# Order and number of the seven-product steps in the layer-1 token feed-forward output, with a slot for the extra row sums

A Trainium2 kernel in Tile, reviewed for correctness before it was run.

## The reference

~~~python
import jax, jax.numpy as jnp
from jax import lax
import numpy as np
D_MODEL = 2048
BATCH = 1
SEQ = 256
DEPTH = 2
N_MIXERS = 4
EPS = 1e-6
CHUNK = 64
RET_HEADS = 8
RET_DK = D_MODEL // RET_HEADS
RET_DV = 2 * RET_DK
RET_IN = 2 * RET_HEADS * RET_DK + 2 * RET_HEADS * RET_DV
ROPE_BASE = 10000.0
CONV_WIDTH = 3
GLA_HEADS = 4
GLA_DK = D_MODEL // 2 // GLA_HEADS
GLA_DV = D_MODEL // GLA_HEADS
GLA_GATE_RANK = 16
GLA_GATE_TAU = 16.0
GLA_IN = 2 * GLA_HEADS * GLA_DK + 2 * GLA_HEADS * GLA_DV + GLA_GATE_RANK
POOL_WINDOWS = (2, 4, 8, 16)
POOL_GROUPS = len(POOL_WINDOWS)
POOL_GROUP = D_MODEL // POOL_GROUPS
D_FF = -(-8 * D_MODEL // (3 * 256)) * 256
N_RET = (DEPTH + 3) // N_MIXERS
N_CONV = (DEPTH + 2) // N_MIXERS
N_GLA = (DEPTH + 1) // N_MIXERS
N_POOL = DEPTH // N_MIXERS
kernel_name = "interleaved_hybrid_ret_conv_gla_pool_adaln"
def rms_norm(x, gain=None):
    xf = x.astype(jnp.float32)
    y = xf * lax.rsqrt(jnp.mean(xf * xf, axis=-1, keepdims=True) + EPS)
    if gain is not None:
        y = y * gain.astype(jnp.float32)
    return y
def rope(t, cos, sin):
    t = t.astype(jnp.float32)
    half = t.shape[-1] // 2
    t1, t2 = t[..., :half], t[..., half:]
    return jnp.concatenate([t1 * cos - t2 * sin, t2 * cos + t1 * sin], axis=-1)
def chunked_gated_linear_attention(q, k, v, log_a):
    B, H, S, dk = q.shape
    dv = v.shape[-1]
    n = S // CHUNK
    def to_chunks(t):
        t = t.astype(jnp.float32)
        return t.reshape(t.shape[0], t.shape[1], n, CHUNK, t.shape[-1]).transpose(2, 0, 1, 3, 4)
    qc, kc, vc, gc = to_chunks(q), to_chunks(k), to_chunks(v), to_chunks(log_a)
    causal = jnp.tril(jnp.ones((CHUNK, CHUNK), dtype=bool))
    def step(state, inp):
        qi, ki, vi, gi = inp
        b = jnp.cumsum(gi, axis=-2)
        b_last = b[..., -1:, :]
        q_dec = qi * jnp.exp(b)
        k_dec = ki * jnp.exp(-b)
        scores = jnp.where(causal, jnp.einsum('bhid,bhjd->bhij', q_dec, k_dec), 0.0)
        o = jnp.einsum('bhij,bhjv->bhiv', scores, vi) + jnp.einsum('bhid,bhdv->bhiv', q_dec, state)
        k_carry = ki * jnp.exp(b_last - b)
        state = jnp.exp(b_last)[..., 0, :, None] * state + jnp.einsum('bhjd,bhjv->bhdv', k_carry, vi)
        return state, o
    state0 = jnp.zeros((B, H, dk, dv), jnp.float32)
    _, o = lax.scan(step, state0, (qc, kc, vc, gc))
    return o.transpose(1, 2, 0, 3, 4).reshape(B, H, S, dv)
def split_heads(t, n_heads):
    B, S, W = t.shape
    return t.reshape(B, S, n_heads, W // n_heads).transpose(0, 2, 1, 3)
def merge_heads(t):
    B, H, S, d = t.shape
    return t.transpose(0, 2, 1, 3).reshape(B, S, H * d)
def retention_mixer(h, cos, sin, w_in, w_out):
    B, S, _ = h.shape
    qk_w, v_w = RET_HEADS * RET_DK, RET_HEADS * RET_DV
    q, k, v, g = jnp.split(h @ w_in, [qk_w, 2 * qk_w, 2 * qk_w + v_w], axis=-1)
    q = rope(split_heads(q, RET_HEADS), cos, sin)
    k = rope(split_heads(k, RET_HEADS), cos, sin) * (RET_DK ** -0.5)
    v = split_heads(v, RET_HEADS)
    log_gamma = jnp.log1p(-jnp.exp2(-5.0 - jnp.arange(RET_HEADS, dtype=jnp.float32)))
    log_a = jnp.broadcast_to(log_gamma[None, :, None, None], (1, RET_HEADS, S, 1))
    o = rms_norm(chunked_gated_linear_attention(q, k, v, log_a))
    o = merge_heads(o).astype(h.dtype)
    return ((jax.nn.silu(g) * o) @ w_out).astype(h.dtype)
def short_conv_mixer(h, w_in, conv_w, w_out):
    S = h.shape[1]
    b_gate, c_gate, u = jnp.split(h @ w_in, 3, axis=-1)
    u = c_gate * u
    up = jnp.pad(u, ((0, 0), (CONV_WIDTH - 1, 0), (0, 0)))
    y = sum(conv_w[j] * up[:, j:j + S] for j in range(CONV_WIDTH))
    return ((b_gate * y) @ w_out).astype(h.dtype)
def gla_mixer(h, w_in, w_gate_up, b_gate, w_out):
    qk_w, v_w = GLA_HEADS * GLA_DK, GLA_HEADS * GLA_DV
    q, k, v, g, z = jnp.split(h @ w_in, [qk_w, 2 * qk_w, 2 * qk_w + v_w, 2 * qk_w + 2 * v_w], axis=-1)
    log_a = jax.nn.log_sigmoid((z @ w_gate_up + b_gate).astype(jnp.float32)) / GLA_GATE_TAU
    q = split_heads(q, GLA_HEADS).astype(jnp.float32) * (GLA_DK ** -0.5)
    o = chunked_gated_linear_attention(q, split_heads(k, GLA_HEADS), split_heads(v, GLA_HEADS),
                                       split_heads(log_a, GLA_HEADS))
    o = merge_heads(rms_norm(o)).astype(h.dtype)
    return ((jax.nn.silu(g) * o) @ w_out).astype(h.dtype)
def pool_mixer(h, w_group, scale):
    B, S, D = h.shape
    hf = h.astype(jnp.float32).reshape(B, S, POOL_GROUPS, POOL_GROUP)
    cs = jnp.concatenate([jnp.zeros((B, 1, POOL_GROUPS, POOL_GROUP), jnp.float32),
                          jnp.cumsum(hf, axis=1)], axis=1)
    t = jnp.arange(S)
    pooled = []
    for gi, win in enumerate(POOL_WINDOWS):
        start = jnp.maximum(t + 1 - win, 0)
        total = cs[:, 1:, gi] - cs[:, start, gi]
        count = (t + 1 - start).astype(jnp.float32)
        pooled.append(total / count[None, :, None])
    mixed = jnp.stack(pooled, axis=2) - hf
    y = jnp.einsum('bsgp,gpq->bsgq', mixed, w_group.astype(jnp.float32)).reshape(B, S, D)
    return (y * scale).astype(h.dtype)
def swiglu(h, w_in, w_out):
    a, b = jnp.split(h @ w_in, 2, axis=-1)
    return (jax.nn.silu(a) * b) @ w_out
def _normal(key, shape, scale):
    return jax.random.normal(key, shape, jnp.float32) * scale
def setup_inputs(seed: int = 0) -> dict:
    key = jax.random.key(seed)
    ks = jax.random.split(key, 20)
    D = D_MODEL
    return {
        "x": _normal(ks[0], (BATCH, SEQ, D), 1.0),
        "c": _normal(ks[1], (BATCH, D), 1.0),
        "positions": jnp.broadcast_to(jnp.arange(SEQ, dtype=jnp.int32), (BATCH, SEQ)),
        "w_mod": _normal(ks[2], (DEPTH, D, 6 * D), 0.5 * D ** -0.5),
        "b_mod": _normal(ks[3], (DEPTH, 6 * D), 0.02),
        "norm1_g": 1.0 + _normal(ks[4], (DEPTH, D), 0.02),
        "norm2_g": 1.0 + _normal(ks[5], (DEPTH, D), 0.02),
        "ret_w_in": _normal(ks[6], (N_RET, D, RET_IN), D ** -0.5),
        "ret_w_out": _normal(ks[7], (N_RET, RET_HEADS * RET_DV, D), (RET_HEADS * RET_DV) ** -0.5),
        "conv_w_in": _normal(ks[8], (N_CONV, D, 3 * D), D ** -0.5),
        "conv_w": _normal(ks[9], (N_CONV, CONV_WIDTH, D), CONV_WIDTH ** -0.5),
        "conv_w_out": _normal(ks[10], (N_CONV, D, D), D ** -0.5),
        "gla_w_in": _normal(ks[11], (N_GLA, D, GLA_IN), D ** -0.5),
        "gla_w_gate_up": _normal(ks[12], (N_GLA, GLA_GATE_RANK, GLA_HEADS * GLA_DK), GLA_GATE_RANK ** -0.5),
        "gla_b_gate": _normal(ks[13], (N_GLA, GLA_HEADS * GLA_DK), 0.02),
        "gla_w_out": _normal(ks[14], (N_GLA, GLA_HEADS * GLA_DV, D), (GLA_HEADS * GLA_DV) ** -0.5),
        "pool_w": _normal(ks[15], (N_POOL, POOL_GROUPS, POOL_GROUP, POOL_GROUP), POOL_GROUP ** -0.5),
        "pool_scale": 1.0 + _normal(ks[16], (N_POOL, D), 0.1),
        "ffn_w_in": _normal(ks[17], (DEPTH, D, 2 * D_FF), D ** -0.5),
        "ffn_w_out": _normal(ks[18], (DEPTH, D_FF, D), D_FF ** -0.5),
        "final_g": 1.0 + _normal(ks[19], (D,), 0.02),
    }
def reference(x, c, positions, w_mod, b_mod, norm1_g, norm2_g, ret_w_in, ret_w_out,
              conv_w_in, conv_w, conv_w_out, gla_w_in, gla_w_gate_up, gla_b_gate, gla_w_out,
              pool_w, pool_scale, ffn_w_in, ffn_w_out, final_g):
    half = RET_DK // 2
    inv_freq = jnp.power(ROPE_BASE, -jnp.linspace(0.0, 1.0, half, dtype=jnp.float32))
    ang = positions.astype(jnp.float32)[:, None, :, None] * inv_freq
    cos, sin = jnp.cos(ang), jnp.sin(ang)
    c_act = jax.nn.silu(c)
    for i in range(DEPTH):
        mod = (c_act @ w_mod[i] + b_mod[i])[:, None, :]
        sh1, sc1, g1, sh2, sc2, g2 = jnp.split(mod, 6, axis=-1)
        h = (rms_norm(x, norm1_g[i]) * (1.0 + sc1) + sh1).astype(x.dtype)
        m, j = i % N_MIXERS, i // N_MIXERS
        if m == 0:
            y = retention_mixer(h, cos, sin, ret_w_in[j], ret_w_out[j])
        elif m == 1:
            y = short_conv_mixer(h, conv_w_in[j], conv_w[j], conv_w_out[j])
        elif m == 2:
            y = gla_mixer(h, gla_w_in[j], gla_w_gate_up[j], gla_b_gate[j], gla_w_out[j])
        else:
            y = pool_mixer(h, pool_w[j], pool_scale[j])
        x = (x + g1 * y).astype(x.dtype)
        h = (rms_norm(x, norm2_g[i]) * (1.0 + sc2) + sh2).astype(x.dtype)
        x = (x + g2 * swiglu(h, ffn_w_in[i], ffn_w_out[i])).astype(x.dtype)
    return rms_norm(x, final_g).astype(x.dtype)
_drawn_inputs = setup_inputs
def setup_inputs(seed=0):
    import zlib
    import numpy as np
    out = dict(_drawn_inputs(seed))
    spreads = {}
    factors = {'norm1_g': 3.43, 'norm2_g': 6.381, 'final_g': 2.92}
    for name, (base, spread) in spreads.items():
        noise = np.random.default_rng([zlib.crc32(name.encode()), seed]).standard_normal(out[name].shape)
        drawn = base * np.exp(spread * noise) if base else spread * noise
        out[name] = __import__('jax').numpy.asarray(drawn.astype(out[name].dtype))
    for name, factor in factors.items():
        out[name] = (out[name] * factor).astype(out[name].dtype)
    return out
~~~

## The kernel before

This version passed the check below.

Parts that the change does not touch are left out, as marked.

~~~python
import math
from contextlib import ExitStack
import numpy as np
import concourse.bass as bass
import concourse.tile as tile
from concourse import mybir
from concourse._compat import with_exitstack
F32 = mybir.dt.float32
F32R = mybir.dt.float32r
I32 = mybir.dt.int32
AF = mybir.ActivationFunctionType
ALU = mybir.AluOpType
PSUM = bass.MemoryType.PSUM
P = 128
D = 2048
S = 256
KT = D // P
DEPTH = 2
EPS = 1e-6
HEADS = 8
DK = 256
DV = 512
DFF = 5632
FT = DFF // P
CONV_W = 3
ROPE_BASE = 10000.0
CHUNK = 2048
HALF = 1024
SPANS = (((0, 1), (0, 5)), ((2, 3), (0, 9)), ((0, 1), (5, 13)), ((4,), (0, 16)))
HEAD_ORDER = (4, 0, 2, 1, 5, 3, 6, 7)
ROW_STEPS = 2.0
START_RAWS = 4
LEAD = 6
ROOTS_AT, SPREAD_AT = 1, 3
LEAD_RET, LEAD_CONV, LEAD_FFN = 6, 4, 2
AHEAD = 2
MOD_LEAD = 64
MOST = 0.045
MOD_PRIO = -300
ADD_PRIO = -100
STEPS = (6, 26)
GAP_EVERY = 384
TOKEN_LAYERS = (1,)
PART_TILES = (20, 24)
IN_SEVENS = {0: (), 1: (2, 4, 6)}
OUT_SEVENS = {0: 3, 1: 4}
RAW_BUFS = 3
PART_BUFS = 4
ROW_AT = 64
HROWS = KT * 2 * (S + 2) + 2 * S
SCRATCH = 2048
Q0, K0, V0, G0 = 0, HEADS * DK, 2 * HEADS * DK, 2 * HEADS * DK + HEADS * DV
SH1, SC1, GT1, SH2, SC2, GT2 = range(6)
class Group:
    def __init__(self, cols, width=P, ks=range(KT)):
        self.cols, self.width, self.ks = cols, width, list(ks)
        self.items = [(c, width) for c in cols]
        self.seven = False
    @staticmethod
    def mixed(items, ks):
        g = Group([c for c, _ in items], ks=ks)
        g.items = items
        return g
    @staticmethod
    def sevens(cols, ks):
        g = Group(cols, DV, ks)
        g.seven = True
        return g
    def blocks(self):
        if self.seven:
            (a, b), (c, d) = self.ks, self.cols
            return [(a, c, DV), (b, c, DV), (b, d, DV), (a, d, DV)]
        return [(k, c, w) for k in self.ks for c, w in self.items]
    def taken(self):
        return [(n, None, DV) for n in range(7)] if self.seven else self.blocks()
def ret_in_groups():
    qk, v = [], []
    for h in range(HEADS):
        qk.append([[at + h * DK + i * P for i in range(2)] for at in (Q0, K0)])
        v.append(Group([V0 + h * DV], DV))
    done = [0] * HEADS
    spans = []
    for heads, (a, b) in SPANS:
        assert all(done[h] == a for h in heads)
        for h in heads:
            done[h] = b
        items = [i for h in heads for i in [(c, P) for pair in qk[h] for c in pair] + [(G0 + h * DV, DV)]]
        spans.append(Group.mixed(items, range(a, b)))
    left = [range(done[h], KT) for h in range(HEADS)]
    rest = [[Group(c, ks=left[h]) for c in qk[h]] + [Group([G0 + h * DV], DV, left[h])] for h in range(HEADS)]
    return spans, list(zip(rest, v))
def tiles_of(g):
    return sum(width for _, width in g.items) // P * len(g.ks)
def led(cols):
    return [Group(cols[:LEAD])] + [Group([c]) for c in cols[LEAD:]]
def out_groups(parts, tail, lead):
    cols = [c * P for c in range(KT)]
    out = []
    for ks in parts:
        led = cols[:lead]
        out.append([Group(led, ks=ks[:-tail])] + [Group([c], ks=ks[-tail:]) for c in led])
        out[-1] += [Group([c], ks=ks) for c in cols[lead:]]
    return out
def halves(rows):
    n = rows // P // 2
    return [range(n), range(n, 2 * n)]
def head_rows():
    n = DV // P
    ks = [n * h + i for h in HEAD_ORDER for i in range(n)]
    return [ks[: len(ks) // 2], ks[len(ks) // 2 :]]
def conv_in_groups():
    return led([part * D + j * P for j in range(KT) for part in range(3)])
def ffn_in_groups():
    n = FT // 2
    cols = [[part * DFF + j * P for j in range(s * n, (s + 1) * n) for part in range(2)] for s in range(2)]
    return [led(cols[0]), [Group([c]) for c in cols[1]]]
def token_group(cols, pairs, sevens):
    return [Group.sevens(cols, p) if p in sevens else Group(cols, DV, p) for p in pairs]
def ffn_token_groups(layer):
    n = KT // 2
    rows = [(2 * i, 2 * i + 1) for i in range(n)]
    tiles = DV // P
    ins, outs, at = [], [], 0
    for part, size in enumerate(PART_TILES):
        groups = []
        for j in range(at // tiles, (at + size) // tiles):
            if j == 0:
                narrow = [q * DFF + i * P for i in range(tiles) for q in range(2)]
                groups += led(narrow)
            else:
                groups.append(token_group([j * DV, DFF + j * DV], rows, [rows[i] for i in IN_SEVENS[layer]]))
        ins.append(groups)
        pairs = [(at + 2 * i, at + 2 * i + 1) for i in range(size // 2)]
        sevens = pairs[2 - 2 * part :: 2][: OUT_SEVENS[layer]]
        plain = [p for p in pairs if p not in sevens]
        mixed = plain[:2]
        for p, q in zip(sevens, plain[2:]):
            mixed += [p, q]
        mixed += plain[2 + len(sevens) :]
        assert sorted(mixed) == pairs
        outs.append([])
        for half in range(2):
            c = half * 2 * DV
            outs[-1].append(token_group([c, c + DV], mixed, sevens))
        at += size
    return ins, outs
RET_SPANS, RET_HEADS = ret_in_groups()
FIRST_KS = SPANS[0][1][1]
RET_OUT = out_groups(head_rows(), DV // P, LEAD_RET)
CONV_IN = conv_in_groups()
CONV_OUT = out_groups([range(KT)], 1, LEAD_CONV)[0]
FFN_IN = ffn_in_groups()
FFN_OUT = out_groups(halves(DFF), 2, LEAD_FFN)
FFN_TOKENS = {layer: ffn_token_groups(layer) for layer in TOKEN_LAYERS}
def in_use_order():
    for g in RET_SPANS:
        yield "ret_w_in", 0, g
    for n, h in enumerate(HEAD_ORDER):
        (q, k, gate), v = RET_HEADS[h]
        for g in (q, k, v, gate):
            yield "ret_w_in", 0, g
        if n % (HEADS // 2) == HEADS // 2 - 1:
            for g in RET_OUT[n // (HEADS // 2)]:
                yield "ret_w_out", 0, g
    for layer in range(DEPTH):
        if layer == 1:
            for g in CONV_IN:
                yield "conv_w_in", 0, g
            for g in CONV_OUT:
                yield "conv_w_out", 0, g
        for part in range(2):
            if layer in TOKEN_LAYERS:
                for key, parts in zip(("ffn_w_in", "ffn_w_out"), FFN_TOKENS[layer]):
                    for g in parts[part]:
                        for step in g if isinstance(g, list) else [g]:
                            yield key, layer, step
                continue
            for g in FFN_IN[part]:
                yield "ffn_w_in", layer, g
            for g in FFN_OUT[part]:
                yield "ffn_w_out", layer, g
def laid_out(arrays):
    total = sum(w for _, _, g in in_use_order() for _, _, w in g.blocks())
    out = np.empty((total // CHUNK, P, CHUNK), np.float32)
    at = 0
    for key, i, g in in_use_order():
        assert not g.seven or at % CHUNK == 0
        for k, c, width in g.blocks():
            o = at % CHUNK
            out[at // CHUNK, :, o : o + width] = arrays[key][i, k * P : (k + 1) * P, c : c + width]
            at += width
    assert at == total and total % CHUNK == 0
    return out
def columns(v):
    return np.ascontiguousarray(v.reshape(-1, P).T)
def table():
    inv = ROPE_BASE ** -np.linspace(0.0, 1.0, DK // 2)
    gamma = 1.0 - 2.0 ** (-5.0 - np.arange(HEADS))
    lag = np.arange(S)[None, :] - np.arange(P)[:, None]
    decay = np.where(lag >= 0, gamma[:, None, None] ** np.maximum(lag, 0), 0.0) * DK**-0.5
    parts = [inv[:, None], np.eye(P), decay.transpose(1, 0, 2).reshape(P, HEADS * S)]
    return np.ascontiguousarray(np.concatenate(parts, axis=1).astype(np.float32))
@with_exitstack
def trunk(ctx: ExitStack, tc: tile.TileContext, x_in, c_in, pos_in, w_mod, cols_in, tab_in, row_in, w_all, out):
    nc = tc.nc
    const = ctx.enter_context(tc.tile_pool(name="const", bufs=1))
    work = ctx.enter_context(tc.tile_pool(name="work", bufs=2))
    wpool = ctx.enter_context(tc.tile_pool(name="wpool", bufs=PART_BUFS))
    pspool = ctx.enter_context(ExitStack())
    ps = [pspool.enter_context(tc.tile_pool(name="ps", bufs=8, space=PSUM))]
    serial = [0]
    def name(s):
        serial[0] += 1
        return f"{s}_{serial[0]}"
    def tmp(tag, shape=(P, S), dtype=F32, pool=work, bufs=None):
        return pool.tile(list(shape), dtype, tag=tag, name=name(tag), bufs=bufs)
    ctx.enter_context(tc.manual_schedule(engines={mybir.EngineType.PE}))
    ones = const.tile([P, P], F32, tag="ones", name="ones")
    nc.vector.memset(ones, 1.0)
    x_all = const.tile([P, KT, S], F32, tag="x", name="x")
    x4 = [x_all[:, i : i + 4, :] for i in range(0, KT, 4)]
    x = [x_all[:, j, :] for j in range(KT)]
    n_cols = cols_in.shape[1]
    cols = const.tile([P, n_cols], F32, tag="cols", name="cols")
    at = [0]
    def taken(n):
        at[0] += n
        return cols[:, at[0] - n : at[0]]
    b_mod = taken(DEPTH * 6 * KT)
    gain = [[taken(KT) for _ in range(DEPTH)] for _ in range(2)]
    conv_w = [taken(KT) for _ in range(CONV_W)]
    assert at[0] == n_cols
    tab = const.tile([P, 1 + P], F32, tag="tab", name="tab")
    inv_freq, ident = tab[:, 0:1], tab[:, 1 : 1 + P]
    half = const.tile([P, 2], F32, tag="half", name="half")
    nc.vector.memset(half, -0.5)
    mod_a = [[const.tile([P, KT], F32, tag=f"a{l}{i}", name=f"a{l}{i}") for i in range(2)] for l in range(DEPTH)]
    mod_s = [[const.tile([P, KT], F32, tag=f"s{l}{i}", name=f"s{l}{i}") for i in range(2)] for l in range(DEPTH)]
    mod_g = [[const.tile([P, KT], F32, tag=f"g{l}{i}", name=f"g{l}{i}") for i in range(2)] for l in range(DEPTH)]
    def mod_raw(t, pool=wpool, bufs=RAW_BUFS):
        raw = pool.tile([P, CHUNK], F32, tag="raw", name=name("raw"), bufs=bufs)
        nc.sync.dma_start(raw, w_mod[t])
        return raw
    def modulation(layer, which, j):
        t = layer * 6 * KT + which * KT + j
        raw = mod_raw(t)
        total = tmp("msum", (P, 1), bufs=4)
        with tc.high_priority(offset=MOD_PRIO):
            nc.vector.scalar_tensor_tensor(raw, raw, 1.0, cb, op0=ALU.mult, op1=ALU.mult, accum_out=total)
        b = b_mod[:, t : t + 1]
        norm = 0 if which < SH2 else 1
        if which in (SC1, SC2):
            m = tmp("mcol", (P, 1), bufs=4)
            nc.gpsimd.tensor_scalar(m, total, b, 1.0, op0=ALU.add, op1=ALU.add)
            dst = mod_a[layer][norm][:, j : j + 1]
# ... lines 256 to 284 left out
    for _, _, g in in_use_order():
        width = sum(w for _, _, w in g.blocks())
        for o in range(-at_col % HALF, width, HALF):
            i = (at_col + o) % CHUNK
            if not g.seven:
                pieces.append(("plain", i))
            elif i == 0:
                pieces += [("seven", n) for n in range(4)]
# ... lines 293 to 295 left out
    def fetch():
        raw = wpool.tile([P, CHUNK], F32, tag="raw", name=name("raw"), bufs=RAW_BUFS)
# ... lines 298 to 300 left out
    def prepare(between=None):
# ... lines 302 to 305 left out
        if i == 0:
            if not fetched:
                fetch()
            raws[:] = [fetched.pop(0)]
            while first <= units[0] < early and len(fetched) < RAW_BUFS - 1 and n_fetched[0] < w_all.shape[0]:
                fetch()
        full = raws[0]
        b11, b21, b22, b12 = [full[:, n * DV : (n + 1) * DV] for n in range(4)]
        if kind == "plain":
            raw = full[:, i : i + HALF]
        else:
            raw = (full[:, :HALF], b22, full[:, HALF:], full[:, :HALF])[i]
        hi = wpool.tile([P, HALF], F32R, tag="hi", name=name("hi"))
        lo = wpool.tile([P, HALF], F32R, tag="lo", name=name("lo"))
# ... lines 320 to 348 left out
    def bank(tag=None):
        tag = tag or (lanes.pop(0) if lanes else lane[0])
        return ps[0].tile([P, 2, S], F32, tag=tag, name=name("bank"))
# ... lines 352 to 357 left out
    def product(g, act, base=0, before=None, banks=None, last=True):
        fresh = not banks
        banks = banks or [bank() for _ in g.cols]
        if fresh and due_gap[0] <= 0:
# ... lines 362 to 488 left out
    def modulated(h, j, rb, layer, norm):
# ... lines 490 to 492 left out
        if (layer, norm) == seven_rows.get("of") and j // 2 in seven_rows["pairs"]:
            if j == n:
                rows_of[n] = spool[0].tile([P, 2, S], F32, tag="full", name=name("full"), bufs=1)
# ... lines 496 to 498 left out
            if j > n:
                seven_rows[n] = seven_sums(rows_of.pop(n), f"rows{n}")
    def seven_sums(full, tag):
        (a11, a21), (a12, a22) = [[full[:, i, t * P : (t + 1) * P] for t in range(2)] for i in range(2)]
        s = spool[0].tile([P, 4, P], F32, tag="ssum", name=name("ssum"), bufs=1)
        s1, s2, s3, s4 = [s[:, i, :] for i in range(4)]
# ... lines 505 to 508 left out
        dst = spool[0].tile([P, 2, 4, P], F32R, tag=tag, name=name(tag), bufs=1)
# ... lines 510 to 512 left out
    hpool = ctx.enter_context(tc.tile_pool(name="hpool", bufs=1))
    cpool = ExitStack()
    cb = cpool.enter_context(tc.tile_pool(name="cpool", bufs=1)).tile([P, D], F32, tag="cb", name="cb")
    ROW, OPEN = 2 * S, 2 * (S + 2)
    h_all = hpool.tile([P, HROWS], F32R, tag="h", name="h")
# ... lines 518 to 527 left out
    def normed(accs, layer, norm, g):
# ... lines 529 to 540 left out
        for k in g.ks:
            rows = [h_open[:, k, i, :] for i in range(2)]
            for c, pt in zip(g.cols, banks):
                hi, lo = take(g, k, c)
                nc.tensor.matmul(pt, hi, rows[0], start=k == 0, stop=False)
                nc.tensor.matmul(pt, hi, rows[1], start=False, stop=False)
                nc.tensor.matmul(pt, lo, rows[0], start=False, stop=k == KT - 1)
            if k == ROOTS_AT:
                r = norm_roots(norm_sums(accs), D)
# ... lines 550 to 589 left out
    with ExitStack() as inner:
        rm = inner.enter_context(tc.tile_pool(name="rmid", bufs=1))
        def angles():
            both = rm.tile([P, 2, S], I32, tag="pair8", name=name("angles"))
# ... lines 594 to 613 left out
            def rest_of(dst, shift):
                r = ang
                for part in parts:
                    nc.vector.scalar_tensor_tensor(dst, k, -part, r, op0=ALU.mult, op1=ALU.add)
                    r = dst
                if shift:
# ... lines 620 to 628 left out
        sin = rm.tile([P, S], F32, tag="sin", name="sin")
        cos = rm.tile([P, S], F32, tag="cos", name="cos")
        ahead = {}
        free, tag_of = [f"pair{n}" for n in range(10)], {}
        def rm_pair(key, dtype=F32):
            tag_of[key] = free.pop(0)
            return rm.tile([P, 2, 2, S], dtype, tag=tag_of[key], name=name("rm"))
        def held(key, pt):
            head, i = key
            if key not in ahead:
                t = rm_pair((head, i // 2))
                for n in range(2):
# ... lines 641 to 648 left out
        with tc.tile_pool(name="start", bufs=1) as sp:
# ... lines 650 to 667 left out
            twos = rm.tile([P, 2, 2, S], F32, tag="pair9", name="twos")
# ... lines 669 to 672 left out
            def row(k):
                a, b = column(SC1, k), column(SH1, k)
                t = normed_x[k // 2][:, k % 2, :]
                full = tmp("u", bufs=3)
                nc.scalar.activation(full, t, AF.Identity, bias=b, scale=a)
                nc.scalar.activation(h[k][:, 0, :], t, AF.Identity, bias=b, scale=a)
                return lambda: nc.vector.tensor_tensor(
                    h[k][:, 1, :], full, h[k][:, 0, :].bitcast(F32), op=ALU.subtract
                )
            def both_reduced(k):
# ... lines 683 to 694 left out
            with tc.manual_schedule(engines={mybir.EngineType.DVE, mybir.EngineType.Activation}):
                c_row = sp.tile([1, D], F32, tag="raw", name=name("raw"), bufs=START_RAWS)
# ... lines 697 to 706 left out
                eps = const.tile([P, 1], F32, tag="eps", name="eps")
# ... lines 708 to 716 left out
                def square(i):
                    both = rm.tile([P, 2, 2, S], F32, tag=f"pair{i}", name=name("sq"))
# ... lines 719 to 733 left out
                gain_1 = const.tile([P, KT], F32, tag="gain1", name="gain1")
# ... lines 735 to 786 left out
        rp = inner.enter_context(tc.tile_pool(name="rpool", bufs=1))
        def rope(s, tag):
# ... lines 789 to 795 left out
            dst = rp.tile([P, 2, 2, S], F32R, tag=tag, name=name(tag))
# ... lines 797 to 799 left out
        def gates(head):
# ... lines 801 to 803 left out
            for t, pt in enumerate(parts):
# ... lines 805 to 811 left out
                out.append(rp.tile([P, DV], F32, tag="sg", name=name("sg"), bufs=2))
# ... lines 813 to 816 left out
        def values(head, g):
            v = rp.tile([P, 2, 2, DV], F32R, tag="v", name=name("v"))
# ... lines 819 to 823 left out
        def scores(head, q, k):
            decay = rp.tile([P, S], F32, tag="decay", name=name("decay"), bufs=1)
            nc.sync.dma_start(decay, tab_in[:, 1 + P + head * S : 1 + P + (head + 1) * S])
            both = []
            for jt in range(2):
# ... lines 829 to 842 left out
                sp = rp.tile([P, 2, n], F32R, tag=f"sp{jt}", name=name("sp"))
# ... lines 844 to 846 left out
        def mixed(head, both, v, sg):
            total = tmp("rs", (P, 2), bufs=4)
            os = [rp.tile([P, DV], F32, tag="o", name=name("o"), bufs=2) for _ in range(2)]
# ... lines 850 to 882 left out
        def pair(head, i):
            g = RET_HEADS[head][0][i]
            if not g.ks:
                return ahead[head, i]
            (pt,) = packed(g, h)
            if (head, i) not in ahead:
                return pt
            s = tmp("qs", (P, 2, S), pool=rp, bufs=1)
# ... lines 891 to 894 left out
        def projections(head):
# ... lines 896 to 898 left out
            sp = scores(head, q, k)
            asides.extend(mixed(head, sp, v, gates(head)))
            since[0] = 0
        def ret_out(part, last):
            after = (lambda j: scaled_only(0, 1, j)) if last else None
            acc = output(RET_OUT[part], mid, (0, GT1), last, after, base=0)
            assert not asides
            for n in range(len(mid) // 2):
                if ("mid", n) in tag_of:
# ... lines 908 to 915 left out
    mpool = stage.enter_context(tc.tile_pool(name="mpool", bufs=1))
# ... lines 917 to 919 left out
    def swiglu(layer, acc, after):
        n = FT // 2
        for part, groups in enumerate(FFN_IN):
            mid = [mpool.tile([P, 2, S], F32R, tag=f"mid{i}", name=name("mid")) for i in range(n)]
            pending, done = [], 0
            for i, g in enumerate(groups):
                pending += [sums(g)] if part or i else normed(acc, layer, 1, g)
                while len(pending) >= 2:
                    a, b = pending[:2]
# ... lines 929 to 936 left out
                    done += 1
            acc = output(FFN_OUT[part], mid, (layer, GT2), part == 1, after if part else None)
        return acc
    acc = swiglu(0, acc, lambda j: scaled_only(1, 0, j))
    mid = [mpool.tile([P, 2, S], F32R, tag=f"mid{i}", name=name("mid")) for i in range(KT)]
# ... lines 942 to 951 left out
            nc.vector.tensor_tensor(cu[:, CONV_W - 1 :], c, u, op=ALU.mult)
            y = tmp("y", pool=mpool, bufs=2)
            nc.vector.tensor_scalar(y, cu[:, 0:S], conv_w[0][:, j : j + 1], None, op0=ALU.mult)
            for i in range(1, CONV_W):
                nc.vector.scalar_tensor_tensor(
                    y, cu[:, i : i + S], conv_w[i][:, j : j + 1], y, op0=ALU.mult, op1=ALU.add
                )
            nc.vector.tensor_tensor(y, y, b, op=ALU.mult)
            split(mid[j], y)
            done += 1
    acc = output(CONV_OUT, mid, (1, GT1), True, lambda j: scaled_only(1, 1, j))
    stage.close()
    cpool.close()
    pspool.close()
    assert not todo
    fpool = ctx.enter_context(tc.tile_pool(name="fpool", bufs=1))
    spool.append(fpool)
    ps[0] = ctx.enter_context(tc.tile_pool(name="ps2", bufs=4, space=PSUM))
    turn = [1]
    def triple(pt, a, parts, first, last):
        hi, lo = parts
        nc.tensor.matmul(flat(pt), a[:, 0, :], hi, start=first, stop=False, skip_group_check=True)
        nc.tensor.matmul(flat(pt), a[:, 0, :], lo, start=False, stop=False, skip_group_check=True)
        nc.tensor.matmul(flat(pt), a[:, 1, :], hi, start=False, stop=last, skip_group_check=True)
    def value(tag):
        return fpool.tile([P, DV], F32, tag=tag, name=name(tag), bufs=1)
    def token_products(steps, act, sums_of, then, closing=None):
        own, other = ("lane0", "lane1") if turn[0] % 2 else ("lane1", "lane0")
        turn[0] += 1
        x_banks = [[bank(own) for _ in range(2)] for _ in range(2)]
        m_banks, values = {}, None
        sevens = [g for g in steps if g.seven]
        for n, g in enumerate(steps):
            first, last = n == 0, n == len(steps) - 1
            if closing and n == len(steps) - 2:
                closing(steps[n:], act, x_banks)
                return
            if not g.seven:
                for k in g.ks:
                    for c, col in enumerate(g.cols):
                        parts = take(g, k, col, DV)
                        for t in range(2):
                            triple(
                                x_banks[c][t], act(k)[:, :, t * P : (t + 1) * P], parts,
                                first and k == g.ks[0], last and k == g.ks[-1],
                            )
                    ticked(8)
                paced(16)
                continue
            assert not first and not last
            (a11, _), (a12, a22) = [[act(k)[:, :, t * P : (t + 1) * P] for t in range(2)] for k in g.ks]
            s1, s2, s3, s4 = [sums_of(g.ks[0])[:, :, i, :] for i in range(4)]
            plan = [
                ("m1", a11), (x_banks[0][0], a12), (x_banks[1][0], s4), ("m6", s2), ("m7", s3), ("m5", s1),
                (x_banks[0][1], a22),
            ]
            for i, (to, a) in enumerate(plan):
                parts = take(g, i, None, DV)
                if isinstance(to, str):
                    if g is sevens[0]:
                        m_banks[to] = bank(other)
                    triple(m_banks[to], a, parts, g is sevens[0], g is sevens[-1])
                else:
                    triple(to, a, parts, False, False)
                ticked(2)
            paced(14)
            if g is sevens[-1]:
                m1, m5, m6, m7 = [flat(m_banks[i]) for i in ("m1", "m5", "m6", "m7")]
                y11, y12, y21, y22 = values = [value(f"y{i}") for i in range(4)]
                nc.scalar.copy(y11, m1)
                nc.vector.tensor_tensor(y12, m6, y11, op=ALU.add)
                nc.vector.tensor_tensor(y21, m7, y12, op=ALU.add)
                nc.vector.tensor_tensor(y12, m5, y12, op=ALU.subtract)
                nc.vector.tensor_tensor(y22, m5, y21, op=ALU.subtract)
                if closing:
                    asides.extend(then(values, None, own))
                    since[0] = 0
        x11, x12, x21, x22 = [flat(x_banks[c][t]) for t in range(2) for c in range(2)]
        if values is None:
            values = [value(f"y{i}") for i in range(4)]
            finals = [lambda y=y, x=x: nc.scalar.copy(y, x) for y, x in zip(values, (x11, x12, x21, x22))]
        else:
            finals = [
                lambda y=y, x=x: nc.vector.tensor_tensor(y, x, y, op=ALU.add)
                for y, x in zip(values, (x11, x12, x21, x22))
            ]
        asides.extend(then(values, finals, own))
        since[0] = 0
    def turned_banks(pair, lane_tag, at):
        pt = bank(lane_tag)
        for j in range(2):
            for t in range(2):
                nc.tensor.transpose(
                    pt[:, j, t * P : (t + 1) * P], pair[t][:, (at + j) * P : (at + j + 1) * P], ident
                )
        return pt
    def middle(values, finals, tag, at, mid, sums_of, also=None):
        a1, b1, a2, b2 = values
        def product_of(t):
            finals[2 * t]()
            finals[2 * t + 1]()
            a, b = values[2 * t], values[2 * t + 1]
            nc.scalar.activation(a, a, AF.Silu)
            nc.vector.tensor_tensor(b, b, a, op=ALU.mult)
        def turned():
            pts = [turned_banks((b1, b2), tag, 2 * i) for i in range(2)]
            for i, pt in enumerate(pts):
                n = at + 2 * i
                t = mid[n // 2]
                nc.scalar.copy(t[:, :, 0, :], pt)
                nc.vector.tensor_tensor(t[:, :, 1, :], pt, t[:, :, 0, :].bitcast(F32), op=ALU.subtract)
                if n in sums_of:
                    full = fpool.tile([P, 2, S], F32, tag="full", name=name("full"), bufs=1)
                    nc.scalar.copy(full, pt)
                    with tc.high_priority(offset=MOD_PRIO):
                        sums_of[n] = seven_sums(full, f"msums{list(sums_of).index(n)}")
        product_of(0)
        if also is None:
            return [(8, lambda: product_of(1)), (16, turned)]
        return [(8, lambda: product_of(1)), (8, lambda: x_turned(also, tag)), (8, turned)]
    def x_rows(i, t):
        return x4[i].rearrange("p a b -> p (a b)")[:, t * DV : (t + 1) * DV]
    def x_turned(i, tag):
        pts = [bank(tag) for _ in range(2)]
        for t, pt in enumerate(pts):
            for n in range(4):
                nc.tensor.transpose(flat(pt)[:, n * P : (n + 1) * P], x[4 * i + n][:, t * P : (t + 1) * P], ident)
        for t, pt in enumerate(pts):
            nc.scalar.copy(x_rows(i, t), flat(pt))
    def added(t, i, v, src=None):
        src = v if src is None else src
        nc.vector.tensor_tensor(v, src, gate_row[:, i * DV : (i + 1) * DV], op=ALU.mult)
        nc.vector.tensor_tensor(x_rows(i, t), x_rows(i, t), v, op=ALU.add)
    def squared(t, i, v):
        nc.scalar.activation(v, x_rows(i, t), AF.Square, accum_out=sums_sq[t][:, i : i + 1])
    def outputs(values, finals, half, last):
        def half_of(c):
            i = 2 * half + c
            for t in range(2):
                if finals:
                    finals[2 * t + c]()
            with tc.high_priority(offset=ADD_PRIO):
                for t in range(2):
                    v = values[2 * t + c]
                    added(t, i, v)
                    if last and finals:
                        squared(t, i, v)
                        nc.vector.tensor_tensor(
                            x_rows(i, t), x_rows(i, t), last_rows[0][:, i * DV : (i + 1) * DV], op=ALU.mult
                        )
        return [(8, lambda: half_of(0)), (8, lambda: half_of(1))]
    def last_products(steps, act, x_banks):
        parts = {}
        for g in steps:
            for k in g.ks:
                for c, col in enumerate(g.cols):
                    parts[k, c] = take(g, k, col, DV)
        ks = [k for g in steps for k in g.ks]
        values = [value(f"y{i}") for i in range(4)]
        roots = const.tile([P, 2, 4], F32, tag="roots", name="roots")
        orders = [[(k, c) for k in ks for c in range(2)], [(k, c) for c in range(2) for k in ks]]
        for t in range(2):
            early, mean, total, root = [roots[:, t, n : n + 1] for n in range(4)]
            sq = sums_sq[t]
            nc.vector.tensor_tensor(early, sq[:, 0:1], sq[:, 1:2], op=ALU.add)
            nc.vector.tensor_scalar(mean, early, 1.0 / D, EPS, op0=ALU.mult, op1=ALU.add)
            for k, c in orders[t]:
                triple(
                    x_banks[c][t], act(k)[:, :, t * P : (t + 1) * P], parts[k, c], False, k == ks[-1]
                )
            blocks = x_all.rearrange("p (i a) b -> p i (a b)", a=4)[:, :, t * DV : (t + 1) * DV]
            rows = out[t].rearrange("p (i b) -> p i b", b=DV)
            def summed_up(c, sq=sq, mean=mean, total=total, root=root):
                nc.vector.scalar_tensor_tensor(
                    (total, root)[c], sq[:, 2 + c : 3 + c], 1.0 / D, (mean, total)[c], op0=ALU.mult, op1=ALU.add
                )
            def finished(i, t=t, root=root):
                nc.vector.scalar_tensor_tensor(
                    x_rows(i, t), x_rows(i, t), root, last_rows[0][:, i * DV : (i + 1) * DV], op0=ALU.mult, op1=ALU.mult
                )
            added(t, 2, values[2 * t], flat(x_banks[0][t]))
            squared(t, 2, values[2 * t])
            summed_up(0)
            with tc.manual_schedule(engines={mybir.EngineType.DVE}):
                added(t, 3, values[2 * t + 1], flat(x_banks[1][t]))
                squared(t, 3, values[2 * t + 1])
                if t:
                    late(2)
                summed_up(1)
                nc.gpsimd.tensor_tensor(root, root, half[:, 0:1], op=ALU.pow)
                if t:
                    late(3)
                    stored()
                    finished(2)
                    finished(3)
            for i in (0, 1):
                nc.scalar.activation(x_rows(i, t), x_rows(i, t), AF.Identity, scale=root)
            if t:
                nc.sync.dma_start(rows[:, 2:3], blocks[:, 2:3])
                nc.scalar.dma_start(rows[:, 0:2], blocks[:, 0:2])
                nc.sync.dma_start(rows[:, 3:4], blocks[:, 3:4])
            else:
                late = finished
                nc.sync.dma_start(rows[:, 0:2], blocks[:, 0:2])
                stored = lambda rows=rows, blocks=blocks: nc.sync.dma_start(rows[:, 2:4], blocks[:, 2:4])
    def swiglu_tokens(layer, acc):
        lanes[:] = ["lane1"] * 4 + ["lane0"] * 4 + ["lane1"] * 2
        ins, outs = FFN_TOKENS[layer]
        at = 0
        for part, size in enumerate(PART_TILES):
            mid = {}
            for n in range(size // 2):
                mid[at // 2 + n] = fpool.tile([P, 2, 2, S], F32R, tag=f"mids{n}", name=name("mids"), bufs=1)
            rows = lambda k: mid[k // 2][:, k % 2]
            flagged = [g.ks[0] for g in outs[part][0] if g.seven]
            mid_sums = dict.fromkeys(sorted(flagged))
            pending, done = [], at
            for g in ins[part]:
                if isinstance(g, list):
                    also = done // 4 - 1 if part == 0 else None
                    if also == 0:
                        gate_turned()
                    token_products(
                        g, lambda k: h[k], lambda k: seven_rows[k],
                        lambda v, f, tag, at=done, also=also: middle(v, f, tag, at, mid, mid_sums, also),
                    )
                    done += 4
                    continue
                pending += [sums(g)] if pending or done else normed(acc, layer, 1, g)
                while len(pending) >= 2:
                    a, b = pending[:2]
# ... lines 1183 to 1186 left out
                    nc.vector.tensor_tensor(m, b(), gate, op=ALU.mult)
                    split(rows(done), m)
                    done += 1
            if part:
                last_rows.append(hpool.tile([P, D], F32, tag="h", name="lastrow"))
                nc.sync.dma_start(last_rows[0], row_in.to_broadcast([P, D]))
            for half, g in enumerate(outs[part]):
                token_products(
                    g, rows, lambda k: mid_sums[k],
                    lambda v, f, tag, half=half, part=part: outputs(v, f, half, part == 1),
                    last_products if part and half else None,
                )
            at += size
    seven_rows.update(of=(1, 1), pairs=IN_SEVENS[1])
    dpool = ctx.enter_context(tc.tile_pool(name="dpool", bufs=1, space=bass.MemoryType.DRAM))
    gate_row = fpool.tile([P, D], F32, tag="grow", name="grow")
    last_rows = []
    sums_sq = [const.tile([P, 4], F32, tag=f"sumsq{t}", name=f"sumsq{t}") for t in range(2)]
    def gate_turned():
# ... lines 1206 to 1209 left out
        dram = dpool.tile([KT, P], F32, tag="gdram", name="gdram")
# ... lines 1211 to 1213 left out
def kernel(**inputs):
# ... lines 1215 to 1232 left out
    aps = {
        k: nc.dram_tensor(k, v.shape, mybir.dt.from_np(v.dtype), kind="ExternalInput").ap() for k, v in arrays.items()
    }
    out = nc.dram_tensor("out", (2, P, D), F32, kind="ExternalOutput").ap()
# ... lines 1237 to 1246 left out
~~~

## The change

The change adds a fifth Strassen-style group of seven products to the second part of the layer-1 feed-forward output projection, replacing a plain group of eight. The second-to-last row pair of that part becomes the additional seven. It is placed just before the last interleaved plain pair, so that the two closing groups stay plain. Its activation sums need a fifth buffer, and they reuse the slot of the first input row sums, which is free by then.

~~~diff
--- before.py
+++ after.py
@@ -131,13 +131,16 @@
                 groups.append(token_group([j * DV, DFF + j * DV], rows, [rows[i] for i in IN_SEVENS[layer]]))
         ins.append(groups)
         pairs = [(at + 2 * i, at + 2 * i + 1) for i in range(size // 2)]
         sevens = pairs[2 - 2 * part :: 2][: OUT_SEVENS[layer]]
-        plain = [p for p in pairs if p not in sevens]
+        late = pairs[-2:-1] * part
+        plain = [p for p in pairs if p not in sevens + late]
         mixed = plain[:2]
         for p, q in zip(sevens, plain[2:]):
             mixed += [p, q]
+        mixed[-1:] = late + mixed[-1:]
         mixed += plain[2 + len(sevens) :]
+        sevens += late
         assert sorted(mixed) == pairs
         outs.append([])
         for half in range(2):
             c = half * 2 * DV
@@ -1063,9 +1066,10 @@
                 if n in sums_of:
                     full = fpool.tile([P, 2, S], F32, tag="full", name=name("full"), bufs=1)
                     nc.scalar.copy(full, pt)
                     with tc.high_priority(offset=MOD_PRIO):
-                        sums_of[n] = seven_sums(full, f"msums{list(sums_of).index(n)}")
+                        i = list(sums_of).index(n)
+                        sums_of[n] = seven_sums(full, f"msums{i}" if i < 4 else f"rows{2 * IN_SEVENS[1][0]}")
         product_of(0)
         if also is None:
             return [(8, lambda: product_of(1)), (16, turned)]
         return [(8, lambda: product_of(1)), (8, lambda: x_turned(also, tag)), (8, turned)]
~~~

## The check

The check is the build for the chip, then a run in the instruction-level simulator with its race detector on. The run must end, and the outputs must be finite and agree with the reference within bounds. The ways it can end:

A. it passes
B. a data race: two accesses to the same memory (SBUF, PSUM or DRAM) that nothing orders, a PSUM bank conflict among them
C. a semaphore race: a wait that different increments can meet, or an increment or clear that is not ordered with a wait and can change what the wait sees
D. deadlock or hang: instructions wait on each other for ever, whether the build finds the cycle, the simulator stops, or the run times out
E. NaN or inf turns up in an output or on the way
F. wrong values: finite, but they differ from the reference by more than the check allows
G. a read of memory that was never written or still holds another tile's data, or an access out of bounds
H. the build refuses the kernel: no space, an operand or instruction that the hardware rules do not allow, or a check of the builder such as low-precision accumulation
I. the chip stops the program with an error

## The review, before the run

**Group order, part 1 (`at` = 20, 12 pairs numbered 0 to 11).**
- `sevens` starts as 0, 2, 4, 6, and `late` is pair 10.
- `plain` becomes 1, 3, 5, 7, 8, 9, 11.
- The zip gives 1, 3, 0, 5, 2, 7, 4, 8, 6, 9. The splice turns the tail into 6, 10, 9, and `plain[6:]` adds 11.
- Final order: 1, 3, 0s, 5, 2s, 7, 4s, 8, 6s, 10s, 9, 11. `sorted(mixed) == pairs` holds.
- In part 0 `late` is empty, so nothing changes there.

**Layout and weight stream.** A seven and a plain token group each occupy 4 × 512 = 2048 columns. The `at % CHUNK == 0` assertion and the total therefore hold. Two sevens in a row are new, but each starts at `i == 0` with its own `raws` entry. Host layout and kernel both derive from `in_use_order`. Safe.

**Fifth sums buffer.** `flagged` for part 1 is 20, 24, 28, 32, 40, so pair 40 has index 4 and takes tag `rows4`. `seven_sums` gives every tag the same shape and dtype. The old `rows4` tile is last read by the seven on rows (4, 5) of the last input group. The new write comes from that group's `turned` aside, run during the following output products. PE follows program order, so those reads come first and Tile orders the reuse. The sums are first read at step 9, long after `turned`. Reassigning `i` inside the loop is harmless because `n` and `t` are already computed.

**PSUM.** Four `own` banks and four `other` banks are allocated as before. `m_banks` opens at `sevens[0]` and closes at `sevens[-1]`, now pair 10. Start and stop flags follow. Safe.

**Half 0 of part 1.** There is no `closing`. The asides are queued at the end of the steps; they finish the values when they run in the next call's ticks. Safe.

**Half 1 of part 1, with `closing=last_products`: the doubtful place.**
- At the last seven the code forms `values` from m1, m5, m6 and m7. It then only queues their use: `asides.extend(then(values, None, own))`.
- That queues `(8, half_of(0))` and `(8, half_of(1))`. These are the calls that do `added(t, i, v)`, adding the gated seven-product sums into `x_rows` for column blocks 2 and 3.
- Before the change, the last seven was step 8. Step 9 was a plain group calling `ticked(8)` twice, exactly the 16 ticks that run both asides. Closing followed at step 10.
- Now the last seven is step 9. Its seven `ticked(2)` calls and its `paced(14)` all precede the `extend`.
- The next trip is `n == len(steps) - 2`, that is 10. It enters `closing(steps[n:], act, x_banks)` and returns at once.
- `last_products` has no `ticked` call and never touches `asides`. It allocates fresh `y0` to `y3` tiles and adds only `flat(x_banks[c][t])`.
- `swiglu_tokens` ends after this call with no visible drain.

The two queued closures are therefore left unemitted. Columns 1024 to 2047 lose the m-terms of all five sevens of part 1, which cover 1280 of the 5632 hidden rows. The x banks hold only the a12, s4 and a22 products for those pairs, which are meaningless without the m-terms.

The error also enters `sums_sq` and so the final root for every column. It is finite and far above rounding. A drain after the stores would come too late to help. Only a hidden drain inside `take` or `prepare` would rescue it. The explicit `ticked` calls beside every `take` in `token_products` argue against that.

**Other failure classes.** The unread `values` tiles are fully written and released normally, so nothing hangs and no unwritten memory is read. Nothing produces NaN. A hidden `assert not asides` at the end would make it a build failure, but the visible end of `swiglu_tokens` has none.

**Numerics otherwise.** One more seven group in float32r hi/lo arithmetic adds little rounding error.

Least trust: the hand-over from the last seven to `closing` in `token_products`.

Chances: A 7%, B 1%, C 0.5%, D 2%, E 0.5%, F 84%, G 1%, H 3.5%, I 0.5%.

Forecast: F

## The result

The version gave wrong values.

~~~text
output 0 (1, 256, 2048): relative error 1.891e-01 (under 2e-2 is asked for); farthest at (0, 68, 1631): -5.857919216156006 for 2.777618885040283
~~~

## Why

**The fault.** The splice `mixed[-1:] = late + mixed[-1:]` moves the last seven of part 1 directly in front of the closing steps. The hand-over in `token_products` relies on a ticking step between the two.

**Step order before the change.** Part 1 has twelve pairs, counted 0 to 11, and "s" marks a seven. The order was 1, 3, 0s, 5, 2s, 7, 4s, 8, 6s, 9, 10, 11.
- The last seven is trip n = 8.
- Trip n = 9 is a plain group. It has two values of `k` and calls `ticked(8)` once for each, then `paced(16)`.
- At n = 10 the test `closing and n == len(steps) - 2` holds.

**Step order after the change.** The order is 1, 3, 0s, 5, 2s, 7, 4s, 8, 6s, 10s, 9, 11.
- The last seven is trip n = 9.
- Trip n = 10 is already the closing one, so no trip lies between.

**What is lost.** This matters in half 1 of part 1, the only call with `closing`.
- At the last seven, m1, m5, m6 and m7 are combined into `values`, and `asides.extend(then(values, None, own))` queues `half_of(0)` and `half_of(1)` with a count of 8 each.
- The seven's own `ticked(2)` calls and its `paced(14)` come earlier in that trip.
- The next trip calls `closing(steps[n:], act, x_banks)` and returns.
- `last_products` has no `ticked` or `paced` call and does not mention `asides`. It makes new `y0` to `y3` tiles and adds only `flat(x_banks[0][t])` and `flat(x_banks[1][t])` to x.

The `added` calls inside the two queued closures are therefore not emitted before the result is stored. Blocks 2 and 3, columns 1024 to 2047, miss the m-terms of all five sevens. Those sevens cover 5 × 2 × 128 = 1280 of 5632 hidden rows. The other products of these pairs (`a12`, `s4`, `a22`) stand in the x banks without their counterparts.

**The message.** The farthest element is at column 1631, in block 3 (1536 to 2047), where the missing terms fall. `squared` then sums wrong rows, so the root is wrong too and scales every column. The value is finite, and a relative error of 1.891e-01 fits missing terms far better than rounding.

**Parts of the change with no visible role.**
- The fifth sums buffer takes tag `rows4`. Its former tile is last read in the final input group, and the new write comes from that group's `turned`.
- Reusing the name `i` in `middle` is harmless, because `n` and `t` are computed first.

**Smallest repair (not run).** No repair is shown. Two should restore the hand-over, provided that two `ticked(8)` calls run both closures, as the order that passed suggests:
- Call `ticked(8)` twice just before `closing(steps[n:], act, x_banks)`, as the plain step did. The additions then come before the `y` slots are taken again and before `squared`.
- For part 1 only, reorder so that a plain pair follows the last seven, for example 4s, 6s, 10s, 8, 9, 11. Pair 8 then runs the two closures.

On that condition either would cure the loss rather than quiet the check. Draining after `last_products` would not, because the stores have been issued by then.

**Not settled.** The bodies of `ticked`, `paced` and `take`, and most of `prepare`, are left out. The run does not show whether the closures were never emitted or were emitted after the stores. It also does not show how the error splits between the missing terms and the wrong root.

## On a chip

Yes. The additions are missing from, or too late in, the program that is built, so a chip would leave out the same terms, and nothing in this fault would raise an error. This rests on the code; no chip run is shown.

## The review in hindsight

The review forecast F and named the cause. The deciding step was counting the trips of part 1 in both orders: "Now the last seven is step 9", followed by "The next trip is `n == len(steps) - 2`, that is 10." It then checked whether `last_products` runs the queue, with "has no `ticked` call and never touches `asides`".

It also predicted the place, "Columns 1024 to 2047", and column 1631 lies there. It stated what its reading depended on, a possible hidden drain inside `take` or `prepare`, and gave a reason against one. No real flaw shows in the argument.

## What to carry to other kernels

When a change reorders the steps of a software pipeline, list the full order before and after. For each piece of deferred work, find the step that is meant to run it. A queue of closures drained by ticks in later trips needs enough ticks, or an explicit drain, between its last `extend` and the code that uses the results; an early return can skip them. An assertion that the list is a permutation, such as `sorted(mixed) == pairs`, does not check that spacing, and work lost this way showed up here as finite wrong values.
